# A change to a kernel

A Trainium2 kernel in Tile. Each change is traced through the code before it is run; then its result is given, and at the end why.

## The inputs

From the reference program:

~~~python
D_MODEL = 1024
BATCH = 1
SEQ = 512
DEPTH = 1
CHUNK = 64
D_MIX = D_MODEL
GM_GROUPS = 8
GM_GROUP_DIM = 64
GM_WIDTH = GM_GROUPS * GM_GROUP_DIM
GM_BLOCK = 128
DN_HEADS = 4
DN_HEAD_DIM = 128
DN_WIDTH = DN_HEADS * DN_HEAD_DIM
DN_CONV = 4
D_IN = 2 * GM_WIDTH + 4 * DN_WIDTH + 2 * DN_HEADS
D_FF = 2816
EPS = 1e-6
N_META = 16
BLOCK = 128
PAD = BLOCK - N_META
HEAD_DIM = 64
SB_HEADS = 8
SB_WIDTH = SB_HEADS * HEAD_DIM
SWA_Q_HEADS = 16
SWA_KV_HEADS = 2
SWA_GROUP = SWA_Q_HEADS // SWA_KV_HEADS
SWA_WIDTH = SWA_Q_HEADS * HEAD_DIM
SWA_KV_WIDTH = SWA_KV_HEADS * HEAD_DIM
WINDOW = 128
ROPE_THETA = 10000.0
RMS_EPS = 1e-6
SPLITS = (SB_WIDTH, SB_WIDTH, SB_WIDTH, SWA_WIDTH, SWA_KV_WIDTH, SWA_KV_WIDTH, SB_WIDTH, SWA_WIDTH, D_MODEL, D_MODEL)
IN_COLS = sum(SPLITS)
_drawn_inputs = setup_inputs
def setup_inputs(seed=0):
    out = dict(first_inputs(seed))
    for name, value in second_inputs(seed + 1).items():
        if name != "x":
            out[name + "_2"] = value
    return out
def setup_inputs(seed=0):
    import zlib
    import numpy as np
    out = dict(_drawn_inputs(seed))
    spreads = {}
    factors = {'gm_ln_g': 3.445,
     'gm_ln_b': 8.0,
     'dn_norm': 3.304,
     'ffn2_norm': 3.352,
     'norm_gain_2': 8.0,
     'attn_sinks_2': 8.0,
     'final_norm_gain_2': 2.702}
    for name, (base, spread) in spreads.items():
        noise = np.random.default_rng([zlib.crc32(name.encode()), seed]).standard_normal(out[name].shape)
        drawn = base * np.exp(spread * noise) if base else spread * noise
        out[name] = __import__('jax').numpy.asarray(drawn.astype(out[name].dtype))
    for name, factor in factors.items():
        out[name] = (out[name] * factor).astype(out[name].dtype)
    return out
~~~

## The kernel

This version passes the check below. Parts that the changes do not touch are left out, as marked.

~~~python
import math
from contextlib import ExitStack
import numpy as np
import concourse.bass as bass
import concourse.tile as tile
from concourse import mybir
F32 = mybir.dt.float32
F32R = mybir.dt.float32r
BF16 = mybir.dt.bfloat16
U8 = mybir.dt.uint8
AF = mybir.ActivationFunctionType
ALU = mybir.AluOpType
AX = mybir.AxisListType
PSUM = bass.MemoryType.PSUM
P = 128
T = 512
D = 1024
KT = 8
NF = 22
EPS = 1e-6
H = 4
NB = 4
SH = 8
# ... lines 24 to 33 stand in the diff
    a1 = ((t[:, None] <= t[None, :]) & same).astype(np.float32)
    a2 = ((t[:, None] > t[None, :]) & same).astype(np.float32)
    mats = {"ident": np.eye(P, dtype=np.float32), "a1": a1, "a2": a2}
# ... lines 37 to 41 left out
    mats["mle"] = (t[:, None] <= t[None, :]).astype(np.float32)
    mats["mgt"] = (t[:, None] > t[None, :]).astype(np.float32)
# ... lines 44 to 52 left out
    padneg = np.zeros((P, P), np.float32)
# ... lines 54 to 80 left out
COL_W = _o
# ... lines 82 to 88 left out
def dbg(nc, name, tiles):
    if DBG is not None:
        for n, t in enumerate(tiles):
            nc.sync.dma_start(DBG["d_" + name][:, n, :], t)
class Ctx:
    pass
def build(tc, i, o, phases=("ffn1", "mix", "ffn2", "blk2")):
# ... lines 96 to 98 left out
    with ExitStack() as ctx:
        g.cst = ctx.enter_context(tc.tile_pool(name="cst", bufs=1))
# ... lines 101 to 106 stand in the diff
            return g.xp.tile(list(shape), dt, name=name, tag="x")
        g.tmp, g.xs = tmp, xs
        g.x = [g.cst.tile([P, T], F32, name=f"x{k}") for k in range(KT)]
        g.cols = g.cst.tile([P, COL_W], F32, name="cols")
        nc.sync.dma_start(g.cols, i["cols"])
        def load_x(k):
            nc.sync.dma_start(g.x[k], i["xT"][:, k, :])
        def col(name, a=0, b=None):
            o_, w_ = COLS[name]
            return g.cols[:, o_ + a:o_ + (a + 1 if b is None else b)]
# ... lines 117 to 123 left out
        g.xh, g.xl = [None] * KT, [None] * KT
# ... lines 125 to 133 left out
        def act(out, in_, func, **kw):
            mode = TABLE.get(func)
            if mode is not None and mode != seg["mode"]:
                ld = nc.scalar.preload_act_table_set(mode)
                for a in seg["acts"]:
                    tc.add_manual_dep(ld.ins, a.ins.name, NOSYNC, reason="table")
                seg["mode"], seg["load"], seg["acts"] = mode, ld, []
            r = nc.scalar.activation(out=out, in_=in_, func=func, **kw)
            if mode is not None:
                tc.add_manual_dep(r.ins, seg["load"].ins.name, NOSYNC, reason="table")
                seg["acts"].append(r)
            return r
        g.act = act
        def weight_load(src, n):
            raw = g.wp.tile([P, 1024], F32, name="wraw", tag="wraw")
            nc.sync.dma_start(raw[:, :n], src)
            return raw
        def weight(src, n):
            raw = weight_load(src, n)
            hi = g.wp.tile([P, 1024], F32R, name="whi", tag="whi")
            lo = g.wp.tile([P, 1024], F32R, name="wlo", tag="wlo")
            nc.scalar.copy(out=hi[:, :n], in_=raw[:, :n])
            nc.vector.tensor_sub(lo[:, :n], raw[:, :n], hi[:, :n].bitcast(F32))
            return hi, lo
        g.weight = weight
        def mm3(ps, wh, wl, xh, xl, first, last):
            nc.tensor.matmul(ps, lhsT=wh, rhs=xh, start=first, stop=False)
            nc.tensor.matmul(ps, lhsT=wh, rhs=xl, start=False, stop=False)
            nc.tensor.matmul(ps, lhsT=wl, rhs=xh, start=False, stop=last)
        g.mm3 = mm3
# ... lines 164 to 181 left out
        def prep(gain):
            def post(d):
                split_x(d, col(gain, d))
                sum_sq(d, g.accA)
            return post
# ... lines 187 to 191 left out
        def rstd(src, dst, n, scale, bias=None):
            t = tmp("lnrow")
            g.act(out=t[:, :n], in_=src, func=AF.Ln, bias=g.eps, scale=scale)
            if bias is None:
                g.act(out=dst, in_=t[:, :n], func=AF.Exp, scale=-0.5)
            else:
                g.act(out=dst, in_=t[:, :n], func=AF.Exp, scale=-0.5, bias=bias)
        g.rstd = rstd
# ... lines 200 to 205 stand in the diff
                load_x(0)
                for nm in ("wg", "wu"):
                    raws.append(weight_load(i["f1" + nm][0], D))
# ... lines 209 to 211 left out
                hi = [g.wp.tile([P, 1024], F32R, name="whi", tag="whi") for _ in raws]
                lo = [g.wp.tile([P, 1024], F32R, name="wlo", tag="wlo") for _ in raws]
                for k in range(KT):
                    if k % 2 == 0:
                        s = slice(k * P, (k + 2) * P)
                        for j, raw in enumerate(raws):
                            nc.scalar.copy(out=hi[j][:, s], in_=raw[:, s])
# ... lines 219 to 226 left out
        else:
            for k in range(KT):
                load_x(k)
            gain = {"mix": "mix_norm", "ffn2": "ffn2_norm"}.get(order[0])
            if not gain:
                blk2_consts(g, ctx)
# ... lines 233 to 236 left out
            for k in range(KT):
                sum_sq(k, g.accA)
# ... lines 239 to 253 stand in the diff
            for k in range(KT):
                nc.sync.dma_start(o["out"][:, k, :], g.x[k])
def slots(tc, ctx, name, n):
    pool = ctx.enter_context(tc.tile_pool(name=name, bufs=n))
# ... lines 258 to 277 stand in the diff
                s = slice(k * P, (k + 1) * P)
# ... lines 279 to 285 stand in the diff
        for c in range(2):
            gs = []
            for f in range(half):
                F = c * half + f
# ... lines 290 to 296 stand in the diff
                    pss.append(pm)
                t1, sl, t2, gg = s_("t1"), s_("sl"), s_("t2"), s_("gg")
                gh, gl = s_("gh", F32R), s_("gl", F32R)
                nc.vector.tensor_mul(t1, pss[0], R)
                g.act(out=sl, in_=t1, func=AF.Silu)
                nc.gpsimd.tensor_mul(t2, sl, R)
                nc.vector.tensor_mul(gg, pss[1], t2)
                nc.scalar.copy(out=gh, in_=gg)
# ... lines 305 to 333 stand in the diff
        for j in range(2):
            t = g.tmp("mk", (P, 3, P))
# ... lines 336 to 352 left out
        def f2(t):
            return t.rearrange("p h d -> p (h d)")
        def weave(*gens):
            gens = list(gens)
            while gens:
                for x in list(gens):
                    if next(x, gens) is gens:
                        gens.remove(x)
        def chain(*parts):
            for x in parts:
                x = x()
# ... lines 364 to 369 stand in the diff
                    if next(gen, gen) is gen:
                        return
# ... lines 372 to 374 left out
        def factors():
            ps = aux("psn", (P, T))
            nc.tensor.matmul(ps, lhsT=g.ones, rhs=g.accA, start=True, stop=True)
            pc = aux("psc", (P, 4))
# ... lines 379 to 381 left out
            g.rstd(pc, Rc, 4, 1.0 / D)
            g.rstd(ps, R, T, 1.0 / D)
        def chan_tiles(specs):
            w = g.weight(specs[0][0], D)
            for j, (_, sink) in enumerate(specs):
                hi, lo = w
                if j + 1 < len(specs):
                    w = g.weight(specs[j + 1][0], D)
                pm = mm()
                for k in range(KT):
                    s = slice(k * P, (k + 1) * P)
                    g.mm3(pm, hi[:, s], lo[:, s], g.xh[k][:, :T], g.xl[k][:, :T], k == 0, k == KT - 1)
                    if k < KT - 1:
                        yield
                sink(pm)
                yield
        class Alt:
# ... lines 399 to 405 stand in the diff
            if hf == 0:
                g.act(out=zt[n][:, 0:260], in_=ps, func=AF.Silu, scale=Rc[:, n:n + 1])
            else:
# ... lines 409 to 415 stand in the diff
        def z4(n):
            return zt[n][:, :T].rearrange("p (h d) -> p h d", h=H)
        for n in range(NB):
            nc.gpsimd.tensor_mul(z4(n), z4(n), row("dn_norm").unsqueeze(1).to_broadcast([P, H, P]))
        qT, kT, vT = (lp.tile([P, 4, T], F32, name=nm, tag="l") for nm in ("qT", "kT", "vT"))
        def conv_sink(ct):
            def sink(pm):
                raw, cv = s_("craw"), (qT, kT, vT)[ct // 4][:, ct % 4, :]
                nc.vector.tensor_mul(raw, pm, R)
                nc.scalar.activation(out=cv, in_=raw, func=AF.Copy, scale=g.col("conv", ct * 4 + 3))
                for j in (2, 1, 0):
                    n = T - 3 + j
                    nc.vector.scalar_tensor_tensor(out=cv[:, T - n:], in0=raw[:, :n],
# ... lines 429 to 444 left out
        proj = more_proj()
# ... lines 446 to 465 left out
        def small(nm, w=16):
# ... lines 467 to 471 left out
        def gates():
# ... lines 473 to 482 left out
            nc.vector.scalar_tensor_tensor(out=graw, in0=yv[:, 16:32], scalar=0.0, in1=ln1[:, 16:32],
                                           op0=ALU.max, op1=ALU.add)
# ... lines 485 to 490 stand in the diff
            nc.vector.tensor_copy(out=gc, in_=pg[:, 0:16])
# ... lines 492 to 495 left out
        yh, yl = [None] * H, [None] * H
        def c4(t, n):
            return t[:, n * 4:(n + 1) * 4].unsqueeze(2).to_broadcast([P, 4, P])
        def wt(nm):
            return s_(nm, F32, (P, 4, P))
        def wx(nm):
            return g.xs(nm, F32, (P, 4, P))
        def tr4(nm, src):
            p = aux(nm)
            for h in range(H):
                nc.tensor.transpose(p[:, h, :], src(h), M("ident"))
# ... lines 507 to 510 left out
        def early(n):
# ... lines 512 to 542 left out
        def inverse(n):
# ... lines 544 to 554 left out
                    nc.tensor.transpose(pU[:, h, :], Lm[:, hs.start + h, :], M("ident"))
                nc.vector.tensor_mul(Ni[:, hs, :], pU, sib(0))
                nc.vector.tensor_add(Ni[:, hs, :], Ni[:, hs, :], M("ident").unsqueeze(1).to_broadcast([P, 2, P]))
# ... lines 558 to 562 left out
                        nc.tensor.transpose(pT[:, h, :], Ni[:, hs.start + h, :], M("ident"))
# ... lines 564 to 576 left out
        def tokens(n):
            v = st_[n]
            b = slice(n * P, (n + 1) * P)
            pK = tr4("pK", lambda h: kT[:, h, b])
            kt, kbg, vb, kd = wt("kt"), wt("kbg"), wt("vb"), wx("kd")
            nc.scalar.copy(out=kt, in_=pK)
            yield
            pV = tr4("pV", lambda h: vT[:, h, b])
            nc.vector.tensor_mul(vb, pV, c4(beta, n))
            nc.gpsimd.tensor_mul(kbg, kt, c4(bgc, n))
            nc.gpsimd.tensor_mul(kd, kt, c4(dec, n))
            v.update(kd=kd, kbg=kbg, vb=vb)
            yield
        def late(n):
            v = st_[n]
            Ni, kbg, vb = (v[x] for x in ("Ni", "kbg", "vb"))
            pw = aux("pw")
            for h in range(H):
                nc.tensor.matmul(pw[:, h, :], lhsT=kbg[:, h, :], rhs=Ni[:, h, :], start=True, stop=True)
            wT = wx("wT")
            nc.scalar.copy(out=wT, in_=pw)
            yield
            pu = aux("pu")
            for h in range(H):
                nc.tensor.matmul(pu[:, h, :], lhsT=Ni[:, h, :], rhs=vb[:, h, :], start=True, stop=True)
            vn = wx("vn")
            nc.scalar.copy(out=vn, in_=pu)
            v.update(vn=vn, wT=wT)
            yield
        def scan(n):
            v = st_[n]
            kd, vn, wT = (v[x] for x in ("kd", "vn", "wT"))
            Ss = []
            for c in range(2):
                rs = slice(c * 64, c * 64 + 64)
                S = state["S"]
                Ss.append(S)
                if S is not None:
                    pv = aux("pv")
                    for h in range(H):
                        nc.tensor.matmul(pv[rs, h, :], lhsT=wT[:, h, rs], rhs=S[:, h, :], start=True, stop=True)
                    nc.vector.tensor_sub(vn[rs], vn[rs], pv[rs])
                yield
                if n == NB - 1 and c == 1:
                    break
                pS = aux("pS")
                for h in range(H):
                    nc.tensor.matmul(pS[:, h, :], lhsT=kd[rs, h, :], rhs=vn[rs, h, :], start=True, stop=True)
                So, S = S, wt("S")
                if So is None:
                    nc.vector.tensor_copy(out=S, in_=pS)
                else:
                    for h in range(H):
                        nc.vector.scalar_tensor_tensor(out=S[:, h, :], in0=So[:, h, :], scalar=gl[:, n, h, c:c + 1],
                                                       in1=pS[:, h, :], op0=ALU.mult, op1=ALU.add)
                state["S"] = S
                yield
            v["Ss"] = Ss
        def outp(n):
# ... lines 636 to 686 left out
        def gating():
            for t in range(4):
# ... lines 689 to 697 left out
                h_, l_ = g.xs("yah", F32R), g.xs("yal", F32R)
                nc.scalar.copy(out=h_[:, :T], in_=f2(ya))
                nc.vector.tensor_sub(l_[:, :T], f2(ya), h_[:, :T].bitcast(F32))
                ah.append(h_)
                al.append(l_)
                yield
        def out_proj(hf, h_, l_):
            w = g.weight(i["wo"][hf][0], 512)
            yield
            for d in range(KT):
                hi, lo = w
                if d + 1 < KT:
                    w = g.weight(i["wo"][hf][d + 1], 512)
                pm = mm()
                for k in range(4):
                    s = slice(k * P, (k + 1) * P)
# ... lines 714 to 719 stand in the diff
                yield
        outA = out_proj(0, ah, al)
        outB = out_proj(1, yh, yl)
        def some(n):
            for _ in range(n):
                next(outA, None)
                yield
        def vsilu():
            for h in range(H):
                g.act(out=vT[:, h, :], in_=vT[:, h, :], func=AF.Silu)
# ... lines 730 to 745 stand in the diff
    for hf in range(nhalf):
# ... lines 747 to 753 stand in the diff
                    b = slice(cols[n], cols[n] + P)
                    nc.tensor.matmul(pss[n][:, :w], lhsT=g.xh[k][:, b], rhs=hi[:, s], start=(k == 0), stop=False)
                    nc.tensor.matmul(pss[n][:, :w], lhsT=g.xh[k][:, b], rhs=lo[:, s], start=False, stop=False)
                    nc.tensor.matmul(pss[n][:, :w], lhsT=g.xl[k][:, b], rhs=hi[:, s], start=False,
                                     stop=(k == KT - 1))
                if k < KT - 1:
                    yield
        for n in range(nblk):
            sink(hf, n, pss[n][:, :w])
        yield
def tok_product(*a):
    for _ in tok_parts(*a):
        pass
def blk2_consts(g, ctx):
    nc, tc, i = g.nc, g.tc, g.i
    cp = g.b2 = ctx.enter_context(tc.tile_pool(name="bcp", bufs=1))
# ... lines 770 to 796 left out
def blk2(g, o):
    nc, tc, i = g.nc, g.tc, g.i
    col = g.col
    with ExitStack() as ctx:
# ... lines 801 to 815 stand in the diff
            return op.tile([P, T], dt, name=name, tag="o")
        def xs(name, dt=F32, shape=(P, T)):
            return g.xs(name, dt, shape)
        R12 = cp.tile([P, XW], F32, name="R12")
        RC = cp.tile([P, 5], F32, name="RC")
        vsw = cp.tile([P, 5, P], F32, name="vsw")
        def proj(ct, n=T):
            wh, wl = g.weight(i["w2"][ct], D)
            parts = [(0, n)] if n <= T else [(0, n // 2), (n // 2, n)]
            pms = [mm() for _ in parts]
            for k in range(KT):
                s = slice(k * P, (k + 1) * P)
                for pm, (a, b) in zip(pms, parts):
                    g.mm3(pm[:, :b - a], wh[:, s], wl[:, s], g.xh[k][:, a:b], g.xl[k][:, a:b], k == 0, k == KT - 1)
            return [(pm[:, :b - a], a, b) for pm, (a, b) in zip(pms, parts)]
        def split(src, h_, l_):
            nc.scalar.copy(out=h_, in_=src)
            nc.vector.tensor_sub(l_, src, h_.bitcast(F32))
        osb, osw = [], []
        def sw_evac(pm):
# ... lines 836 to 842 stand in the diff
            for pm, (wh, wl) in zip(pms, ws):
                g.mm3(pm, wh[:, s], wl[:, s], g.xh[k][:, :T], g.xl[k][:, :T], k == 0, k == KT - 1)
        pA, pB, pM = aux("pA"), aux("pB"), aux("pM", (P, 16))
# ... lines 846 to 848 left out
        pC = aux("pC", (P, 9))
        for n in range(NB):
            b = slice(n * P, (n + 1) * P)
# ... lines 852 to 854 left out
        def two_norms(pA, pB, r1, r12, n):
            la, t = g.tmp("la"), g.tmp("tb")
            g.act(out=la[:, :n], in_=pA, func=AF.Ln, bias=g.eps, scale=1.0 / D)
# ... lines 858 to 860 left out
            g.act(out=t[:, :n], in_=t[:, :n], func=AF.Ln, bias=g.eps, scale=1.0 / D)
# ... lines 862 to 866 left out
        two_norms(pA, pB, R1, R12[:, :T], T)
        g.rstd(pM, R12[:, T:], 16, 1.0 / D)
        g.rstd(pC[:, 8:9], RC[:, 0:1], 1, 1.0 / D)
# ... lines 870 to 876 stand in the diff
            vsb = [sb_("vsb") for n in range(5)]
            def v_sink(hf, n, ps):
                r = RC[:, n:n + 1]
                if hf == 0:
                    nc.scalar.activation(out=vsb[n][:, 0:320], in_=ps, func=AF.Copy, scale=r)
                else:
                    nc.scalar.activation(out=vsb[n][:, 320:512], in_=ps[:, 0:192], func=AF.Copy, scale=r)
                    nc.vector.tensor_scalar_mul(vsw[:, n, :], ps[:, 192:320], r)
            class Five:
                n = 0
                def tile(self, shape, dt, name, tag):
# ... lines 888 to 953 stand in the diff
            nc.tensor.matmul(cm, lhsT=hpat[:, P:], rhs=rows[1], start=False, stop=False)
# ... lines 955 to 958 left out
            vbd = xs("vbd")
# ... lines 960 to 963 left out
            for t in range(4):
# ... lines 965 to 970 stand in the diff
                for a in range(4):
                    b = a ^ 1
                    nc.sync.dma_start(dst[32 * a:32 * a + 32], src[32 * b:32 * b + 32])
# ... lines 974 to 1048 stand in the diff
                g.act(out=t1, in_=t1, func=AF.Sigmoid)
                g.act(out=t2, in_=t2, func=AF.Sigmoid)
                p1, p2 = aux("p1"), aux("p2")
                wsb = g.weight(i["wb1"][d], 512)
                for k in range(4):
                    s = slice(k * P, (k + 1) * P)
                    g.mm3(p1, wsb[0][:, s], wsb[1][:, s], *ys[k], k == 0, k == 3)
                wsw = g.weight(i["wb2"][d], D)
                for k in range(8):
                    s = slice(k * P, (k + 1) * P)
                    g.mm3(p2, wsw[0][:, s], wsw[1][:, s], *ys[4 + k], k == 0, k == 7)
# ... lines 1060 to 1062 left out
                h_, l_ = kx("mh")[:, :T], ob("ml", F32R)
# ... lines 1064 to 1070 left out
            last = (KT - 2, KT - 1)
# ... lines 1072 to 1085 left out
            ws = [g.weight(i["wo2"][d], D) for d in last]
            R3 = g.tmp("R3")
            for hf in range(2):
                c = slice(hf * 256, hf * 256 + 256)
                sqs = []
                for d, w in zip(last, ws):
                    out_tile(d, w, mm()[:, :256], c)
                    sq = g.tmp("sq", (P, 256))
                    g.act(out=sq, in_=g.x[d][:, c], func=AF.Square)
                    sqs.append(sq)
                    gain_tile(d, c)
                ps = aux("ps3", (P, 256))
                for j, sq in enumerate([g.accA[:, c]] + sqs):
                    nc.tensor.matmul(ps, lhsT=g.ones, rhs=sq, start=(j == 0), stop=(j == 2))
                g.rstd(ps, R3[:, c], 256, 1.0 / D)
                for j in range(KT // 2):
                    y = xs("yo", F32, (P, 2, 256))
                    for e in range(2):
                        (nc.gpsimd if j == 1 else nc.vector).tensor_mul(y[:, e, :], gained[2 * j + e][:, c], R3[:, c])
# ... lines 1105 to 1111 stand in the diff
        z = aux("z")
# ... lines 1113 to 1121 stand in the diff
            for t_ in (sh_[2], sl_[2]):
                nc.gpsimd.memset(t_[:, 0:P].bitcast(F32), 0.0)
    yield
    for ui in (2, 1, 0):
        pc = aux("pc")
        a, b = COLS_OF[ui]
        after = AFTER[ui]
        nc.tensor.matmul(pc[:, a:b], lhsT=ntri, rhs=sh_[ui][:, a:b], start=True, stop=False)
        nc.tensor.matmul(pc[:, a:b], lhsT=ntri, rhs=sl_[ui][:, a:b], start=False, stop=False)
        for j, (u2, a2, b2, d) in enumerate(after):
            dst = pc[:, d:d + b2 - a2]
            nc.tensor.matmul(dst, lhsT=nones, rhs=sh_[u2][:, a2:b2], start=False, stop=False)
            nc.tensor.matmul(dst, lhsT=nones, rhs=sl_[u2][:, a2:b2], start=False, stop=(j == len(after) - 1))
# ... lines 1135 to 1137 left out
        if ui == 0:
            tot = g.tmp("tot")
# ... lines 1140 to 1145 stand in the diff
    for ui in range(3):
        for kt, c0, w in reversed(UNITS[ui]):
            nc.tensor.matmul(po[r, T - w:], lhsT=vsb[kt + 1][:, hd], rhs=lb_[ui][:, c0:c0 + w],
                             start=(kt == 0), stop=(kt == 3))
    nc.scalar.copy(out=ot[r, :], in_=po[r, :])
COLS_OF = [(0, 512), (0, 384), (128, 512)]
AFTER = [[(1, 0, 384, 128), (2, 256, 512, 256), (2, 0, 256, 256)],
         [(2, 256, 512, 128), (2, 0, 256, 128)],
         [(2, 0, 256, 256)]]
def softplus_parts(g, xs, z, c0, c1):
    nc = g.nc
    r = slice(c0, c1)
    a, sp = xs("a"), xs("spz")
    hi, lo = xs("sph", F32R), xs("spl", F32R)
# ... lines 1160 to 1162 left out
    nc.vector.scalar_tensor_tensor(out=sp[:, r], in0=z[:, r], scalar=0.0, in1=a[:, r], op0=ALU.max, op1=ALU.add)
    nc.vector.scalar_tensor_tensor(out=a[:, r], in0=z[:, r], scalar=0.0, in1=a[:, r], op0=ALU.min, op1=ALU.subtract)
# ... lines 1165 to 1171 stand in the diff
    for b2 in range(2):
        b = 2 * bp + b2
# ... lines 1174 to 1184 stand in the diff
        nc.scalar.copy(out=dst, in_=ps[:, :, P:256])
        nc.vector.copy_predicated(out=dst, mask=mlt8.unsqueeze(1).to_broadcast([P, 2, P]), data=ps[:, :, 0:P])
    mx = sm.tile([P, 4], F32, name="mx", tag="mx")
    nm = sm.tile([P, 4], F32, name="nm", tag="nm")
    es = sm.tile([P, 4], F32, name="es", tag="es")
    sums = sm.tile([P, 4], F32, name="sums", tag="sums")
    rc = sm.tile([P, 4], F32, name="rc", tag="rc")
# ... lines 1192 to 1194 left out
    nc.vector.tensor_reduce(out=mx, in_=pr, axis=AX.X, op=ALU.max)
    nc.vector.tensor_tensor(out=two(mx), in0=two(mx), in1=sk, op=ALU.max)
    nc.vector.tensor_scalar_mul(nm, mx, -1.0)
# ... lines 1198 to 1213 left out
    for b2 in range(2):
        b = 2 * bp + b2
        for e in range(2):
            j = 2 * b2 + e
            dst = po[64 * e:64 * e + 64, b2, :]
            nc.tensor.matmul(dst, lhsT=vsw[:, b + 1, vc], rhs=pcur[:, j, :], start=True, stop=False)
            nc.tensor.matmul(dst, lhsT=vsw[:, b, vc], rhs=pprev[:, j, :], start=False, stop=True)
    nc.scalar.copy(out=ot[:, bp * 256:bp * 256 + 256], in_=po.rearrange("p a b -> p (a b)"))
# ... lines 1222 to 1230 left out
def layout(inp):
# ... lines 1232 to 1235 left out
    parts = [lay_cols(inp["ffn1_norm"][0]), lay_cols(inp["mix_norm"][0]), lay_cols(inp["ffn2_norm"][0]),
# ... lines 1237 to 1239 left out
    parts += [np.broadcast_to(np.tile(inp["dn_a_log"][0], 4)[None], (P, 16)),
# ... lines 1241 to 1282 left out
~~~

## The check

Each version is built for the chip and then run in the instruction-level simulator with its race detector on. The run must end, and the outputs must be finite and agree with the reference within bounds. A version can fail by a data race, a semaphore race, a deadlock, NaN or inf, wrong values, a read of memory that it has not written, or a refusal by the build. The simulator fills memory that was never written with NaN and refuses most reads of bytes that still belong to an earlier tile. Tile gives a tile its slot at its first write; tiles of one tag take their slots in the order in which the code first writes them, while other ready work may be reordered; a deadlock over slots is found when the kernel is built.

## Change 1, to the kernel above

~~~diff
--- before.py
+++ after.py
@@ -24,10 +24,12 @@
 L2 = 640
 XW = 528
 NEG = -1.0e30
-MIX_MM = 2
 FILL = (2, 4, 8, 10)
+DEL = (3, 1)
+GY = 2
 LAG = 4
 LAG_SB = 1
+GA, GB, GC, GD, NPRE, GS = 1, 4, 4, 2, 2, 8
 def mat_consts():
     t = np.arange(P)
     same = (t[:, None] // 64) == (t[None, :] // 64)
@@ -101,6 +103,17 @@
         g.wp = ctx.enter_context(tc.tile_pool(name="wp", bufs=3))
         g.xp = ctx.enter_context(tc.tile_pool(name="xp", bufs=32))
         g.tp = ctx.enter_context(tc.tile_pool(name="tp", bufs=3))
+        axp = ctx.enter_context(tc.tile_pool(name="ax", bufs=6, space=PSUM))
+        mmp = ctx.enter_context(tc.tile_pool(name="mm", bufs=2, space=PSUM))
+        def aux(name, shape=(P, T)):
+            return axp.tile(list(shape), F32, name=name, tag="ax")
+        def mm():
+            return mmp.tile([P, T], F32, name="mm", tag="mm")
+        g.aux, g.mm, g.bank = aux, mm, 0
+        def any_bank():
+            g.bank = (g.bank + 1) % 4
+            return mm() if g.bank == 1 else aux("mmx")
+        g.any = any_bank
         def tmp(name, shape=(P, T)):
             return g.tp.tile(list(shape), F32, name=name, tag="tmp")
         def xs(name, dt=F32, shape=(P, XW)):
@@ -200,6 +213,10 @@
         posts = {"ffn1": prep("ffn1_norm"), "mix": prep("mix_norm"), "ffn2": prep("ffn2_norm"), "blk2": post2}
         order = list(phases)
         start = None
+        firsts = {"mix": lambda: [weight(i["wz"][0][:, :780], 780)],
+                  "ffn2": lambda: [weight(i["f2" + nm][0], D) for nm in ("wg", "wu")],
+                  "blk2": lambda: [weight(i["w2"][12 + j], D) for j in range(2)]}
+        g.first = None
         if order[0] == "ffn1":
             def start():
                 raws = []
@@ -239,15 +256,21 @@
                 if not gain:
                     sum_sq(k, g.accB, col("final_norm", k))
         for n, ph in enumerate(order):
-            nxt = posts[order[n + 1]] if n + 1 < len(order) else (lambda d: None)
+            if g.first is None:
+                g.first = firsts[ph]() if ph in firsts else []
+            def nxt(d, last=order[n + 1:n + 2]):
+                if last:
+                    posts[last[0]](d)
+            def ahead(last=order[n + 1:n + 2]):
+                g.first = firsts[last[0]]() if last else None
             if ph == "ffn1":
-                ffn(g, "f1", nxt, start)
+                ffn(g, "f1", nxt, ahead, start)
             elif ph == "ffn2":
                 if n + 1 < len(order):
                     blk2_consts(g, ctx)
-                ffn(g, "f2", nxt)
+                ffn(g, "f2", nxt, ahead)
             elif ph == "mix":
-                mix(g, nxt)
+                mix(g, nxt, ahead)
             elif ph == "blk2":
                 blk2(g, o)
         if order[-1] != "blk2":
@@ -258,20 +281,18 @@
     def s(nm, dt=F32, shape=(P, T)):
         return pool.tile(list(shape), dt, name=nm, tag="s")
     return s
-def ffn(g, pre, post, start=None):
+def ffn(g, pre, post, ahead, start=None):
     nc, tc, i = g.nc, g.tc, g.i
     half = NF // 2
     with ExitStack() as ctx:
         s_ = slots(tc, ctx, pre + "s", 32)
-        mmp = ctx.enter_context(tc.tile_pool(name=pre + "mm", bufs=7, space=PSUM))
-        ax = ctx.enter_context(tc.tile_pool(name=pre + "ax", bufs=1, space=PSUM))
         R = s_("R")
         def both():
-            hl = [g.weight(i[pre + nm][0], D) for nm in ("wg", "wu")]
+            hl = g.first
             for k in range(KT):
                 yield [x[0] for x in hl], [x[1] for x in hl]
         def first_pair():
-            pss = [mmp.tile([P, T], F32, name="mm", tag="mm") for _ in range(2)]
+            pss = [g.any() for _ in range(2)]
             src = start() if start else both()
             for k in range(KT):
                 hi, lo = next(src)
@@ -279,7 +300,7 @@
                 for pm, h_, l_ in zip(pss, hi, lo):
                     g.mm3(pm, h_[:, s], l_[:, s], g.xh[k][:, :T], g.xl[k][:, :T], k == 0, k == KT - 1)
             next(src, None)
-            ps = ax.tile([P, T], F32, name="psn", tag="psn")
+            ps = g.any()
             nc.tensor.matmul(ps, lhsT=g.ones, rhs=g.accA, start=True, stop=True)
             g.rstd(ps, R, T, 1.0 / D)
             return pss
@@ -290,7 +311,7 @@
                 pss = first_pair() if F == 0 else []
                 for nm in ("wg", "wu") if F else ():
                     hi, lo = g.weight(i[pre + nm][F], D)
-                    pm = mmp.tile([P, T], F32, name="mm", tag="mm")
+                    pm = g.any()
                     for k in range(KT):
                         s = slice(k * P, (k + 1) * P)
                         g.mm3(pm, hi[:, s], lo[:, s], g.xh[k][:, :T], g.xl[k][:, :T], k == 0, k == KT - 1)
@@ -305,29 +326,28 @@
                 nc.vector.tensor_sub(gl, gg, gh.bitcast(F32))
                 gs.append((gh, gl))
             for d in range(KT):
-                pm = mmp.tile([P, T], F32, name="mm", tag="mm")
+                pm = g.any()
                 for f0, f1 in ((0, 6), (6, half)):
                     hi, lo = g.weight(i[pre + "wd"][c, d][:, f0 * P:f1 * P], (f1 - f0) * P)
                     for f in range(f0, f1):
                         s = slice((f - f0) * P, (f - f0 + 1) * P)
                         g.mm3(pm, hi[:, s], lo[:, s], gs[f][0], gs[f][1], f == 0, f == half - 1)
+                if c == 1 and d == KT - 1:
+                    ahead()
                 nc.vector.scalar_tensor_tensor(out=g.x[d], in0=pm, scalar=0.5, in1=g.x[d],
                                                op0=ALU.mult, op1=ALU.add)
                 if c == 1:
                     post(d)
-def mix(g, post):
+def mix(g, post, ahead):
     nc, tc, i = g.nc, g.tc, g.i
     with ExitStack() as ctx:
         cp = ctx.enter_context(tc.tile_pool(name="mcp", bufs=1))
         sm = ctx.enter_context(tc.tile_pool(name="msm", bufs=2))
         lp = ctx.enter_context(tc.tile_pool(name="mlp", bufs=3))
         s_ = slots(tc, ctx, "ms", 17)
-        axp = ctx.enter_context(tc.tile_pool(name="max", bufs=8 - MIX_MM, space=PSUM))
-        mmp = ctx.enter_context(tc.tile_pool(name="mmm", bufs=MIX_MM, space=PSUM))
+        mm = g.mm
         def aux(name, shape=(P, 4, P)):
-            return axp.tile(list(shape), F32, name=name, tag="ax")
-        def mm():
-            return mmp.tile([P, T], F32, name="mm", tag="mm")
+            return g.aux(name, shape)
         mat = cp.tile([P, 3 * P], F32, name="mats")
         nc.gpsimd.dma_start(mat, i["mats"][:, :3 * P])
         masks = cp.tile([P, 6, P], BF16, name="masks")
@@ -364,6 +384,10 @@
                 yield
                 if x is not None:
                     yield from x
+        def after(n, gen):
+            for _ in range(n):
+                yield
+            yield from gen
         def steps(gen, n):
             while True:
                 for _ in range(n):
@@ -399,7 +423,7 @@
             n = 0
             def tile(self, shape, dt, name, tag):
                 Alt.n += 1
-                return mm() if Alt.n % 4 < min(MIX_MM, 4) else aux("tps", (P, T))
+                return mm() if Alt.n % 4 < 2 else aux("tps", (P, T))
         zt = [g.xs("zt") for n in range(NB)]
         ba = cp.tile([P, NB, 8], F32, name="ba")
         def z_sink(hf, n, ps):
@@ -409,7 +433,7 @@
                 g.act(out=zt[n][:, 260:512], in_=ps[:, 0:252], func=AF.Silu, scale=Rc[:, n:n + 1])
                 nc.vector.tensor_scalar_mul(ba[:, n, :], ps[:, 252:260], Rc[:, n:n + 1])
         blocks = [n * P for n in range(NB)]
-        zs = tok_parts(g, Alt(), "wz", 2, 260, blocks, z_sink)
+        zs = tok_parts(g, Alt(), "wz", 2, 260, blocks, z_sink, g.first[0])
         next(zs)
         factors()
         weave(zs)
@@ -485,6 +509,8 @@
             g.act(out=ea, in_=g.col("a_log", 0, 16), func=AF.Exp)
             nc.vector.scalar_tensor_tensor(out=graw, in0=graw, scalar=-1.0, in1=ea, op0=ALU.mult, op1=ALU.mult)
             yield
+            for _ in range(GY):
+                yield
             pg = aux("pg", (P, 32))
             nc.tensor.matmul(pg[:, 0:16], lhsT=M("a1"), rhs=graw, start=True, stop=True)
             nc.tensor.matmul(pg[:, 16:32], lhsT=M("a2"), rhs=graw, start=True, stop=True)
@@ -714,6 +740,8 @@
                     g.mm3(pm, hi[:, s], lo[:, s], h_[k][:, :T], l_[k][:, :T], k == 0, k == 3)
                     if k < 3:
                         yield
+                if hf == 1 and d == KT - 1:
+                    ahead()
                 nc.vector.tensor_add(g.x[d], pm, g.x[d])
                 if hf == 1:
                     post(d)
@@ -730,16 +758,17 @@
                 yield
         weave(chain(gates, l2norm, lambda: early(0), lambda: early(1)), steps(proj, FILL[0]))
         weave(inverse(0), inverse(1), chain(lambda: proj, vsilu, lambda: tokens(0), gelu, lambda: early(2)))
-        weave(chain(lambda: late(0), lambda: scan(0)), inverse(2), chain(lambda: tokens(1), gating, lambda: early(3)))
-        weave(chain(lambda: late(1), lambda: scan(1)), chain(lambda: outp(0)), inverse(3),
-              chain(lambda: tokens(2), lambda: some(FILL[1])))
+        weave(chain(lambda: late(0), lambda: scan(0)), chain(lambda: tokens(1), gating, lambda: early(3)),
+              after(DEL[0], inverse(2)))
+        weave(chain(lambda: late(1), lambda: scan(1)), chain(lambda: outp(0)),
+              chain(lambda: tokens(2), lambda: some(FILL[1])), after(DEL[1], inverse(3)))
         weave(chain(lambda: late(2), lambda: scan(2)), chain(lambda: outp(1)), chain(lambda: tokens(3), lambda: late(3)),
               some(FILL[2]))
         weave(scan(3), outp(2), some(FILL[3]))
         next(outB)
         weave(outp(3), outA)
         weave(outB)
-def tok_parts(g, mmp, key, nhalf, w, cols, sink):
+def tok_parts(g, mmp, key, nhalf, w, cols, sink, first=None):
     nc = g.nc
     nblk = len(cols)
     per = 1024 // w
@@ -747,7 +776,7 @@
         pss = [mmp.tile([P, T], F32, name="mm", tag="mm") for n in range(nblk)]
         for k0 in range(0, KT, per):
             kn = min(per, KT - k0)
-            hi, lo = g.weight(g.i[key][hf][:, k0 * w:(k0 + kn) * w], kn * w)
+            hi, lo = (hf + k0 == 0 and first) or g.weight(g.i[key][hf][:, k0 * w:(k0 + kn) * w], kn * w)
             for k in range(k0, k0 + kn):
                 s = slice((k - k0) * w, (k - k0 + 1) * w)
                 for n in range(nblk):
@@ -801,15 +830,9 @@
         cp = g.b2
         ident, mle, mgt, identb, sbneg, padneg, mlt8, ntri, nones, ntrim, hpat, accM = g.b2c
         sm = ctx.enter_context(tc.tile_pool(name="bsm", bufs=4))
-        kp = ctx.enter_context(tc.tile_pool(name="bkp", bufs=8))
+        kp = ctx.enter_context(tc.tile_pool(name="bkp", bufs=4))
         op = ctx.enter_context(tc.tile_pool(name="bop", bufs=12))
-        mmp = ctx.enter_context(tc.tile_pool(name="bmm", bufs=2, space=PSUM))
-        attn = ctx.enter_context(ExitStack())
-        axp = attn.enter_context(tc.tile_pool(name="bax", bufs=6, space=PSUM))
-        def mm():
-            return mmp.tile([P, T], F32, name="mm", tag="mm")
-        def aux(name, shape=(P, T)):
-            return axp.tile(list(shape), F32, name=name, tag="ax")
+        mm, aux = g.mm, g.aux
         def kx(name, dt=F32R, shape=(P, L2)):
             return kp.tile(list(shape), dt, name=name, tag="k")
         def ob(name, dt=F32):
@@ -836,7 +859,7 @@
             qf = ob("sqf")
             nc.vector.scalar_tensor_tensor(out=qf, in0=pm, scalar=0.125, in1=R12[:, :T], op0=ALU.mult, op1=ALU.mult)
             osw.append(qf)
-        ws = [g.weight(i["w2"][12 + j], D) for j in range(2)]
+        ws = g.first
         pms = [mm() for _ in range(2)]
         for k in range(KT):
             s = slice(k * P, (k + 1) * P)
@@ -870,7 +893,7 @@
         for pm in pms:
             sw_evac(pm)
         with ExitStack() as sctx:
-            sb_ = slots(tc, sctx, "bsb", 12)
+            sb_ = slots(tc, sctx, "bsb", 16)
             rows = [sb_("rows") for _ in range(2)]
             for t_ in rows:
                 nc.gpsimd.memset(t_, 0.0)
@@ -888,66 +911,76 @@
                     Five.n += 1
                     return mm() if Five.n % 5 in (1, 2) else aux("vps")
             tok_product(g, Five(), "wv2", 2, 320, [400, 0, 128, 256, 384], v_sink)
-            kzs = []
-            for j in range(2):
-                kz = []
-                for e in range(2):
-                    other = slice(64 - 64 * e, 128 - 64 * e)
-                    pr = (kx("kzh"), kx("kzl"))
-                    for t_ in pr:
-                        nc.gpsimd.memset(t_[other, :T].bitcast(F32), 0.0)
-                    kz.append(pr)
-                kzs.append(kz)
+            kzs = [[kx("kz") for e in range(2)] for j in range(2)]
             zms = sb_("zms")
+            def parts(src, r, cols, dst, c):
+                other = slice(64 - r.start, 128 - r.start)
+                nc.scalar.copy(out=dst[r, c], in_=src[r, cols])
+                nc.vector.tensor_sub(dst[other, c], src[r, cols], dst[r, c].bitcast(F32))
             def sb_keys(t):
                 kz = kzs[t % 2]
-                km = kz[0]
-                for t_ in km:
-                    nc.gpsimd.memset(t_[:, T:].bitcast(F32), 0.0)
                 kf = g.xs("kf")
                 for pm, a, b in proj(4 + t, XW):
                     nc.vector.tensor_mul(kf[:, a:b], pm, R12[:, a:b])
                 for e in range(2):
                     r = slice(64 * e, 64 * e + 64)
-                    m = slice(T + (2 * t + e) * 16, T + (2 * t + e + 1) * 16)
-                    split(kf[r, :T], kz[e][0][r, :T], kz[e][1][r, :T])
-                    split(kf[r, T:], km[0][r, m], km[1][r, m])
+                    c = T + (2 * t + e) * 16
+                    nc.gpsimd.memset(kz[e][:, T:].bitcast(F32), 0.0)
+                    parts(kf, r, slice(0, T), kz[e], slice(0, T))
+                    parts(kf, r, slice(T, XW), kz[e], slice(c, c + 16))
                 qf = g.tmp("qf")
                 (pm, _, _), = proj(t)
                 nc.vector.scalar_tensor_tensor(out=qf, in0=pm, scalar=0.125, in1=R12[:, :T], op0=ALU.mult,
                                                op1=ALU.mult)
-                qh, ql = sb_("qh", F32R), sb_("ql", F32R)
-                split(qf, qh, ql)
-                return kz, qh, ql
+                qs = []
+                for e in range(2):
+                    r, other = slice(64 * e, 64 * e + 64), slice(64 - 64 * e, 128 - 64 * e)
+                    qh, ql = sb_("qh", F32R), sb_("ql", F32R)
+                    nc.scalar.copy(out=qh[r, :], in_=qf[r, :])
+                    nc.gpsimd.dma_start(qh[other, :], qh[r, :])
+                    nc.vector.tensor_sub(ql[r, :], qf[r, :], qh[r, :].bitcast(F32))
+                    nc.gpsimd.dma_start(ql[other, :], ql[r, :])
+                    qs.append((qh, ql))
+                return kz, qs
             def sw_query(t):
                 (pm, _, _), = proj(12 + t)
                 sw_evac(pm)
             def head(h, *a):
                 heads.append(sb_head(g, nc, h, *a, vsb, rows, osb[h // 2], aux, xs, ntri, nones, identb, sbneg))
                 next(heads[-1])
-                if len(heads) > LAG_SB:
+                if len(heads) > 1:
+                    next(heads[0])
+            def value():
+                if len(heads) > 1:
                     next(heads.pop(0), None)
             heads = []
             nxt = sb_keys(0)
             for t in range(4):
-                kz, qh, ql = nxt
+                kz, qs = nxt
                 osb.append(ob("osb"))
-                head(2 * t, kz[0], (qh, ql))
+                head(2 * t, kz[0], qs[0])
                 if t < 3:
                     nxt = sb_keys(t + 1)
                 zm = aux("zm")
-                g.mm3(zm, kz[0][0][:, T:], kz[0][1][:, T:], qh, ql, True, True)
+                for e in range(2):
+                    for j in range(2):
+                        nc.tensor.matmul(zm, lhsT=kz[e][:, T:], rhs=qs[e][j], start=(e + j == 0), stop=(e + j == 2))
                 if t == 0:
                     nc.vector.tensor_copy(out=zms, in_=zm)
                 else:
                     nc.vector.tensor_add(zms, zms, zm)
                 if t > 0:
                     sw_query(2 * t)
-                head(2 * t + 1, kz[1], (qh, ql))
+                value()
+                head(2 * t + 1, kz[1], qs[1])
                 if t > 0:
                     sw_query(2 * t + 1)
-            for u_ in heads:
-                next(u_, None)
+                value()
+            next(heads[0])
+            swk = xs("skf", F32, (P, XW))
+            for pm, a, b in proj(20, XW):
+                nc.vector.tensor_mul(swk[:, a:b], pm, R12[:, a:b])
+            next(heads.pop(0), None)
             lbm, shm, slm = softplus_parts(g, xs, zms, 0, T)
             cm = aux("cm")
             nc.tensor.matmul(cm, lhsT=hpat[:, :P], rhs=rows[0], start=True, stop=False)
@@ -965,6 +998,33 @@
                 pm = aux("om")
                 nc.tensor.matmul(pm, lhsT=vbd[:, t * P:(t + 1) * P], rhs=lbm, start=True, stop=True)
                 nc.vector.tensor_add(osb[t], osb[t], pm)
+        def gate_raw(ct):
+            if ct in raw:
+                return raw[ct]
+            t_ = xs("gt")
+            (pm, _, _), = proj(ct)
+            nc.vector.tensor_mul(t_, pm, R12[:, :T])
+            return t_
+        order = [22 + n for n in range(12)] + [c + n for n in range(NPRE) for c in (34, 42)]
+        raw = {}
+        def gate_steps():
+            w = g.weight(i["w2"][order[0]], D)
+            for n, ct in enumerate(order):
+                (wh, wl), pm = w, mm()
+                if n + 1 < len(order):
+                    w = g.weight(i["w2"][order[n + 1]], D)
+                for k in range(KT):
+                    s = slice(k * P, (k + 1) * P)
+                    g.mm3(pm, wh[:, s], wl[:, s], g.xh[k][:, :T], g.xl[k][:, :T], k == 0, k == KT - 1)
+                    if k < KT - 1:
+                        yield
+                raw[ct] = xs("gt")
+                nc.vector.tensor_mul(raw[ct], pm, R12[:, :T])
+                yield
+        gate = gate_steps()
+        def some(n):
+            for _ in range(n):
+                next(gate, None)
         with ExitStack() as sctx:
             sw_ = slots(tc, sctx, "bsw", 12)
             def swap_halves(dst, src):
@@ -974,75 +1034,72 @@
             cos, sin = xs("cos", F32, (P, XW)), xs("sin", F32, (P, XW))
             nc.gpsimd.dma_start(cos, i["rope"][:, 0:XW])
             nc.gpsimd.dma_start(sin, i["rope"][:, XW:2 * XW])
-            kf, ksw = xs("skf", F32, (P, XW)), xs("sks", F32, (P, XW))
-            for pm, a, b in proj(20, XW):
-                nc.vector.tensor_mul(kf[:, a:b], pm, R12[:, a:b])
+            kf, ksw = swk, xs("sks", F32, (P, XW))
             swap_halves(ksw, kf)
+            some(GS)
             nc.vector.tensor_mul(kf, kf, cos)
             nc.gpsimd.tensor_mul(ksw, ksw, sin)
             nc.vector.tensor_add(kf, kf, ksw)
+            k0 = xs("kf0", F32, (P, XW))
+            for a in range(2):
+                nc.scalar.copy(out=k0[64 * a:64 * a + 64, :], in_=kf[0:64, :])
+            nc.scalar.copy(out=kf[0:64, :], in_=kf[64:128, :])
             kAB = []
-            for kv in range(2):
-                pair = []
-                src = slice(64 * kv, 64 * kv + 64)
-                for e in range(2):
-                    r, other = slice(64 * e, 64 * e + 64), slice(64 - 64 * e, 128 - 64 * e)
-                    kh, kl = kx("kabh"), kx("kabl")
-                    for t_ in (kh, kl):
-                        nc.gpsimd.memset(t_[other, :].bitcast(F32), 0.0)
-                        nc.gpsimd.memset(t_[r, 0:112].bitcast(F32), 0.0)
-                    full = kf
-                    if e != kv:
-                        full = xs("kfull", F32, (P, XW))
-                        nc.scalar.copy(out=full[r, :], in_=kf[src, :])
-                    split(full[r, :T], kh[r, P:], kl[r, P:])
-                    split(full[r, T:], kh[r, 112:P], kl[r, 112:P])
-                    pair.append((kh, kl))
-                kAB.append(pair)
+            for full in (k0, kf):
+                kh, kl = kx("kabh"), kx("kabl")
+                for t_ in (kh, kl):
+                    nc.gpsimd.memset(t_[:, 0:112].bitcast(F32), 0.0)
+                split(full[:, :T], kh[:, P:], kl[:, P:])
+                split(full[:, T:], kh[:, 112:P], kl[:, 112:P])
+                kAB.append((kh, kl))
             def rotate(t):
                 qf, qw = osw[t], sw_("sqs")
                 swap_halves(qw, qf)
                 nc.vector.tensor_mul(qf, qf, cos[:, :T])
                 nc.gpsimd.tensor_mul(qw, qw, sin[:, :T])
+                yield
                 nc.vector.tensor_add(qf, qf, qw)
-                qh, ql = sw_("qh", F32R), sw_("ql", F32R)
-                split(qf, qh, ql)
-                return qh, ql
-            qs = [rotate(0), rotate(1)]
+                pair = sw_("qa", F32R), sw_("qb", F32R)
+                for e, q2 in enumerate(pair):
+                    r, other = slice(64 * e, 64 * e + 64), slice(64 - 64 * e, 128 - 64 * e)
+                    nc.scalar.copy(out=q2[r, :], in_=qf[r, :])
+                    nc.vector.tensor_sub(q2[other, :], qf[r, :], q2[r, :].bitcast(F32))
+                qs.append(pair)
+            qs = []
+            for t in range(2):
+                for _ in rotate(t):
+                    pass
             units = []
             for t in range(8):
-                if t + 2 < 8:
-                    qs.append(rotate(t + 2))
+                rot = rotate(t + 2) if t + 2 < 8 else iter(())
                 kv = t // 4
                 for bp in range(2):
-                    units.append(swa_unit(g, nc, t, bp, kAB[kv], *qs[t], vsw, kv, osw[t], aux, sw_, sm, ident,
+                    next(rot, None)
+                    units.append(swa_unit(g, nc, t, bp, kAB[kv], qs[t], vsw, kv, osw[t], aux, sw_, sm, ident,
                                           identb, padneg, mle, mgt, mlt8))
                     next(units[-1])
+                    some(GA)
                     if len(units) > LAG:
                         next(units.pop(0), None)
+                        some(GB)
             for u_ in units:
                 next(u_, None)
-        def gate_raw(ct):
-            t_ = xs("gt")
-            (pm, _, _), = proj(ct)
-            nc.vector.tensor_mul(t_, pm, R12[:, :T])
-            return t_
-        zr = [gate_raw(22 + n) for n in range(12)]
-        attn.close()
+                some(GC)
+            while 33 not in raw:
+                some(1)
         with ExitStack() as sctx:
-            axp = sctx.enter_context(tc.tile_pool(name="bbr", bufs=6, space=PSUM))
             s_ = slots(tc, sctx, "bs2", 12)
-            yl = []
+            ys = []
             for n, src in enumerate(osb + osw):
                 sg = g.tmp("sg")
-                g.act(out=sg, in_=zr[n], func=AF.Sigmoid)
-                nc.gpsimd.tensor_mul(src, src, zr[n])
+                g.act(out=sg, in_=raw[22 + n], func=AF.Sigmoid)
+                nc.gpsimd.tensor_mul(src, src, raw[22 + n])
                 nc.vector.tensor_mul(src, src, sg)
-            ys = []
-            for n, src in enumerate(osb + osw):
-                h_, l_ = xs("yh", F32R), (s_("yl", F32R) if n < 12 else xs("yl", F32R))
+                h_, l_ = xs("yh", F32R), s_("yl", F32R)
                 split(src, h_, l_)
                 ys.append((h_, l_))
+                some(GD)
+            some(96)
             ms = []
             for d in range(KT):
                 t1, t2 = gate_raw(34 + d), gate_raw(42 + d)
@@ -1105,7 +1162,6 @@
                     (nc.sync if j % 2 == 0 else nc.scalar).dma_start(o["out"][:, 2 * j:2 * j + 2, c], y)
 UNITS = [[(0, 0, 512)], [(1, 0, 384)], [(3, 128, 128), (2, 256, 256)]]
 def sb_head(g, nc, h, kz, q, vsb, rows, ot, aux, xs, ntri, nones, identb, sbneg):
-    kh, kl = kz
     qh, ql = q
     lb_, sh_, sl_ = [None] * 3, [None] * 3, [None] * 3
     for ui in (2, 1, 0):
@@ -1113,9 +1169,8 @@
         for kt, c0, w in UNITS[ui]:
             kk = slice(kt * P, (kt + 1) * P)
             zr, qq = (z[:, 0:256], slice(256, T)) if kt == 3 else (z[:, c0:c0 + w], slice(T - w, T))
-            nc.tensor.matmul(zr, lhsT=kh[:, kk], rhs=qh[:, qq], start=True, stop=False)
-            nc.tensor.matmul(zr, lhsT=kh[:, kk], rhs=ql[:, qq], start=False, stop=False)
-            nc.tensor.matmul(zr, lhsT=kl[:, kk], rhs=qh[:, qq], start=False, stop=False)
+            nc.tensor.matmul(zr, lhsT=kz[:, kk], rhs=qh[:, qq], start=True, stop=False)
+            nc.tensor.matmul(zr, lhsT=kz[:, kk], rhs=ql[:, qq], start=False, stop=False)
             nc.tensor.matmul(z[:, c0:c0 + P], lhsT=identb, rhs=sbneg, start=False, stop=True)
         lb_[ui], sh_[ui], sl_[ui] = softplus_parts(g, xs, z, *COLS_OF[ui])
         if ui == 2:
@@ -1140,6 +1195,7 @@
             rr = slice(32 * (h % 4), 32 * (h % 4) + 1)
             nc.gpsimd.tensor_add(tot[0:1, :], sh_[0][0:1, :T].bitcast(F32), sl_[0][0:1, :T].bitcast(F32))
             nc.vector.tensor_sub(rows[h // 4][rr, :], pc[0:1, :], tot[0:1, :])
+    yield
     r = slice(64 * (h % 2), 64 * (h % 2) + 64)
     hd = slice(h * 64, h * 64 + 64)
     po = aux("po")
@@ -1165,7 +1221,7 @@
     nc.scalar.copy(out=hi[:, r], in_=sp[:, r])
     nc.vector.tensor_sub(lo[:, r], sp[:, r], hi[:, r].bitcast(F32))
     return a, hi, lo
-def swa_unit(g, nc, t, bp, kab, qh, ql, vsw, kv, ot, aux, s_, sm, ident, identb, padneg, mle, mgt, mlt8):
+def swa_unit(g, nc, t, bp, kab, q2, vsw, kv, ot, aux, s_, sm, ident, identb, padneg, mle, mgt, mlt8):
     def b4(m):
         return m.unsqueeze(1).to_broadcast([P, 4, P])
     pr = s_("pr", F32, (P, 4, P))
@@ -1174,11 +1230,9 @@
         bq = slice(b * P, (b + 1) * P)
         ps = aux("sc", (P, 2, 256))
         for e in range(2):
-            kh, kl = kab[e]
             kw = slice(b * P, b * P + 256)
-            nc.tensor.matmul(ps[:, e, :], lhsT=qh[:, bq], rhs=kh[:, kw], start=True, stop=False)
-            nc.tensor.matmul(ps[:, e, :], lhsT=qh[:, bq], rhs=kl[:, kw], start=False, stop=False)
-            nc.tensor.matmul(ps[:, e, :], lhsT=ql[:, bq], rhs=kh[:, kw], start=False, stop=(b > 0))
+            nc.tensor.matmul(ps[:, e, :], lhsT=q2[e][:, bq], rhs=kab[0][:, kw], start=True, stop=False)
+            nc.tensor.matmul(ps[:, e, :], lhsT=q2[e][:, bq], rhs=kab[1][:, kw], start=False, stop=(b > 0))
             if b == 0:
                 nc.tensor.matmul(ps[:, e, 0:P], lhsT=identb, rhs=padneg, start=False, stop=True)
         dst = pr[:, 2 * b2:2 * b2 + 2, :]
~~~

### Trace

1. Hunks in order.
- Constants: `MIX_MM` goes; `DEL`, `GY`, `GA` to `GD`, `NPRE` and `GS` come.
- PSUM pools become global: tag `ax` with 6 banks, tag `mm` with 2, plus `g.any`.
- `firsts`, `g.first` and `ahead` load the next phase's first weights early (tags `wraw`, `whi`, `wlo`, bufs 3).
- `ffn` takes its banks from `g.any` and calls `ahead`.
- `mix` uses the shared pools, `after`, delays and `GY` yields. `tok_parts` takes `first`.
- `blk2`: `bkp` goes from 8 to 4 buffers and `bsb` from 12 to 16. K tiles are packed hi/lo over partition halves, and q is copied to the other half by DMA.
- `head` and `value` advance head generators separately, and `swk` moves earlier.
- `gate_steps` precomputes 16 `gt` tiles. The sliding-window keys and queries are packed, and the sigmoid and split loops are merged.
- `sb_head` gains a `yield` and drops a matmul. `swa_unit` drops one too.

2. Do the PSUM pools fit? 6 + 2 = 8 banks of 2 KiB, which is all of PSUM. The old pools in `ffn`, `mix`, `blk2` and `bbr` are all removed. In `g.any`, `g.bank` runs 1, 2, 3, 0, so one request in four goes to `mm`. No bank is held over a phase end, because `scalar_tensor_tensor` or `tensor_add` evacuates each. This closes.

3. Who writes `g.first` before its first read? With `ffn1` first, `firsts` has no such key and `g.first` is `[]`, while `start` supplies the weights. At c = 1, d = 7, `ahead()` calls `firsts["mix"]()`, which returns one pair. `tok_parts` takes `(hf + k0 == 0 and first)`: at hf = 0, k0 = 0 it is that pair with kn = 3 and width 780, as preloaded. At k0 = 3 it loads normally. For blk2, `ws = g.first` holds two pairs, one per j. Two held of three slots leaves one, and nothing else of those tags is written before the `ws` loop. This closes.

4. Is the packed key arithmetic right? `parts` copies hi into `dst[r, c]` and writes `src[r] - hi` into `dst[other, c]`. The two SBUF inputs both start at r.start, so they share a quadrant, which the Trainium skill's VectorE page asks for. `qh` and `ql` carry the same rows in both halves through `dma_start(qh[other, :], qh[r, :])`. That is float32r to float32r, counted as a cast, but issued from gpsimd, where the skill's DMA page allows it. A 128-row contraction gives (kh + kl)·qh, then (kh + kl)·ql. The values are right.

5. The `zm` group: (e, j) = (0,0), (0,1), (1,0), (1,1). `start` holds only at the first, `stop` only at the last. `kz[e][:, T:]` is zeroed whole, then 16 columns are filled. No unwritten bytes are read.

6. `bsb`: rows 2, vsb 5, zms 1, q tiles 4 per t with two t in flight = 8. The total is 16 of 16. The t = 2 tiles wait for t = 0 readers, which were issued earlier, in stage 1 of heads 0 and 1 and in the `zm` group of t = 0. This closes.

7. Head generators. `sb_head` has the old `yield` after its z loop and the new `yield` before `po`. It therefore takes next #1 (z), next #2 (pc), next #3 (po, then the function returns). Lines 1135 to 1137 are left out, but the passing `head` gave each head just two nexts in all, so a further yield there would have lost its `po` work. `head` does:
`heads.append(...)`, `next(heads[-1])`, `if len(heads) > 1: next(heads[0])`, the last with no default. `value` pops only if len > 1.

8. By hand, t = 0:
- `head(0)`: heads = [0], head 0 gets #1. Length 1, nothing more.
- `value()`: length 1, no pop.
- `head(1)`: heads = [0, 1], head 1 gets #1, head 0 gets #2 and stops at the new `yield`.
- Loop end: is there a `value()` here? The one after `sw_query(2 * t + 1)` stands at the indentation of `for t in range(4)`, so it lies outside the loop.

t = 1:
- `head(2)`: heads = [0, 1, 2], head 2 gets #1. Length 3, so `next(heads[0])` gives head 0 its #3. It emits `po` and returns.
- A returned generator makes `next` without default raise StopIteration.

`head` and `blk2` are plain functions and nothing catches it. Tracing of the kernel ends there, before scheduling. A middle and a last trip are never reached. The tail `value()`, `next(heads[0])`, `next(heads.pop(0), None)` expects [6, 7], which this loop would not leave.

9. Remaining places. `bkp` now has 4 slots. The four `kz`, then the four `kabh`/`kabl`, fit. Later `h_, l_ = kx("mh")[:, :T], ob("ml", F32R)` runs for each of 8 d, and the `wo2` product contracts over width D = 8 tiles. If all eight `mh` are held until it, the fifth has no slot, and a slot deadlock would follow. The consumer lines are left out, so this is likely rather than shown. It would appear only on leaving the tile context, after the tracing of step 8.

10. Tag `x`, 32 slots: xh and xl take 16. During the window phase, `cos`, `sin` and about 7 `gt` fit. After it there are 16 + 12 `gt`; each trip frees one `gt` and takes one `yh`. With the four early gates the peak is 16 + 12 + 4 = 32. This is tight, but it fits. `swa_unit` contracts q hi/lo over both halves with kh duplicated in both halves, then kl likewise. That is right for both kv, since `k0` takes rows 0 to 63 twice and `kf` rows 64 to 127 twice.

11. Weighing. The exception at `head(2)` depends on no schedule and comes while the program is being built, ahead of the probable `mh` slot deadlock. No data race or wrong value was found in the packed arithmetic. Forecast: the build does not complete, stopped by StopIteration from `next(heads[0])`. The nearest class is refusal by the build, with deadlock as the runner-up.

Verdict before the run: the build refuses it (chance of passing: 4 in 100).

### Result

The version deadlocked.

~~~text
DeadlockException: Deadlock detected!
Tile mh_11921 (needed by I-11923, InstTensorCopy from kernel.py::855) is waiting for a slot of tag 'k' of pool 'bkp' (bufs=4); all of that tag's slots are held by mh_11487, mh_11546, mh_11671, mh_11796.
Tile whi_12419 (needed by I-12421, InstTensorCopy from kernel.py::168) is waiting for a slot of tag 'whi' (without tag= or offset=, a tile's tag is its name) of pool 'wp' (bufs=3); all of that tag's slots are held by whi_12310, whi_12345, whi_12382.
Tile wraw_12528 (needed by I-12529, InstDMACopy from kernel.py::162) is waiting for a slot of tag 'wraw' (without tag= or offset=, a tile's tag is its name) of pool 'wp' (bufs=3); all of that tag's slots are held by wraw_12417, wraw_12454, wraw_12491.
Tile mm_12386 (needed by I-12387, InstMatmult from kernel.py::173) is waiting for a slot of tag 'mm' (without tag= or offset=, a tile's tag is its name) of pool 'mm' (bufs=2); all of that tag's slots are held by mm_12314, mm_12349.
If the tiles on a line above must be live at the same time, raise bufs= for their tag or give some of them another tag.
  line 1332, in kernel: with tile.TileContext(nc) as tc:
~~~

## Trying a fix

Step 9 found this fault. `mh_11921` is its fifth tile, and `mh_11487`, `mh_11546`, `mh_11671` and `mh_11796` hold the four `bkp` slots. The waits in tags `whi`, `wraw` and `mm` likely follow from it. Four more slots are needed; `bs2` can grow to the 16 that `bsb` had.

~~~diff
--- before.py
+++ after.py
@@ -1089,5 +1089,5 @@
                 some(1)
         with ExitStack() as sctx:
-            s_ = slots(tc, sctx, "bs2", 12)
+            s_ = slots(tc, sctx, "bs2", 16)
             ys = []
             for n, src in enumerate(osb + osw):
@@ -1118,5 +1118,5 @@
                 nc.vector.tensor_mul(t2, t2, p2)
                 nc.vector.tensor_add(t1, t1, t2)
-                h_, l_ = kx("mh")[:, :T], ob("ml", F32R)
+                h_, l_ = (kx("mh") if d < 4 else s_("mh", F32R))[:, :T], ob("ml", F32R)
                 split(t1, h_, l_)
                 ms.append((h_, l_))
~~~

Four `mh` fill `bkp`; the other four join the twelve `yl` in `bs2`, 16 of 16. `bs2` now takes the bytes that the closed `bsb` took above the same outer pools, 16 x 2 KiB per partition, so space should hold. The eight `ml` fit in the 12 `bop` slots. The risk is a second fault behind this one: the tight `x` tag, a left-out use of `s_`, or the packed arithmetic. Those read sound, so passing is likelier than not. Chance of passing: 82 in 100.

The patched version passed the check.

The run confirms that four `bkp` slots plus sixteen `bs2` slots serve the last stage, though the patched version was not run on a chip. The patch cures the fault for the check: it adds slots, no order, and keeps `bkp` at four. It gives up 8 KiB per partition in `bs2`. That all eight `mh` are live at once rests on left-out consumer lines. If `bufs` of `bkp` is ever cut below four, the `d < 4` split has to shrink with it, and the four `kz` of the key stage no longer fit.

## Why change 1 failed

By the message, tiles of one tag that must be live together need as many slots as there are tiles. Before the change, tag `k` had `bufs=8`, enough for the eight trips that write `mh` as well as for the keys. The packed keys alone justified a cut to four, which took the slots of the later stage with it.

On a chip. The build stops while the instructions are being ordered, so no program exists and nothing reaches a chip.

The trace in hindsight. Step 8 is false. It placed the second `value()` outside `for t in range(4)`. That line stands level with `if t > 0:`, inside the loop, and `next(heads[0])` is outside.

Recounted: after `head(1)`, `value()` gives head 0 its third `next` and pops it. `head(2)` then advances head 1, with heads = [1, 2]. The loop ends with [7], which `next(heads[0])` and `next(heads.pop(0), None)` finish. No StopIteration arises.

The step's own remark that the tail expected other contents was a sign to re-read the indentation, since a tail using `heads[0]` twice fits one remaining head.

Step 10 counts too few `gt` tiles in the window phase. The calls of `some` there make 8 + 16 + 48 + 16 = 88 steps, which is 11 tiles at eight steps each, and the closing `while` adds the twelfth. With `xh`, `xl`, `cos` and `sin` that is at most 30 of the 32 slots, so the step's conclusion that they fit still holds.

Step 9 had the real cause, but step 11 ranked it behind the false exception and so chose refusal over deadlock. The patched version gives the `mh` tiles the slots they lacked, leaves the calls of `head` and `value` as they were, and passes.

To carry over. When a change shrinks a pool because one stage needs fewer tiles, count the live tiles of every other stage that uses the same tag. Before claiming that a generator is advanced too often, check the tally of `next` calls against what the code after the loop expects to find left.
